# A change to a kernel

A Trainium2 kernel in Tile. Each change is traced through the code before it is run; then its result is given, and at the end why.

## The inputs

From the reference program:

~~~python
D_MODEL = 1024
BATCH = 1
SEQ = 512
DEPTH = 1
CTX_LEN = 256
GRID_W = 64
NORM_EPS = 1e-6
A_GROUPS = 8
A_WIDTH = 1024
A_GW = A_WIDTH // A_GROUPS
A_CHUNK = 128
B_HEADS = 8
B_HEAD_DIM = 128
B_WIDTH = B_HEADS * B_HEAD_DIM
B_CHUNK = 64
SHORT_CONV = 3
D_FF = 2816
FFN_CONV = 3
OFF_K = 0
OFF_V = OFF_K + B_WIDTH
OFF_BA = OFF_V + B_WIDTH
OFF_Q = OFF_BA + 4 * B_HEADS
OFF_Z = OFF_Q + B_WIDTH
OFF_U = OFF_Z + B_WIDTH
OFF_AV = OFF_U + A_WIDTH
OFF_GA = OFF_AV + A_WIDTH
OFF_GB = OFF_GA + D_MODEL
IN_COLS = OFF_GB + D_MODEL
STATE_COLS = OFF_Q
kernel_name = 'hybrid_gmlp_gdn_dit_block'
_first_inputs = setup_inputs
_narrow_inputs = setup_inputs
~~~

The reference program's inputs, by name, type and shape:

~~~text
x: float32 [1, 512, 1024]
c: float32 [1, 1024]
ctx: float32 [1, 256, 1024]
c_ctx: float32 [1024]
w_mod: float32 [1, 1024, 6144]
b_mod: float32 [1, 6144]
norm1_g: float32 [1, 1024]
w_in: float32 [1, 1024, 8224]
conv_qkv: float32 [1, 3, 3072]
a_log: float32 [1, 2, 8]
dt_bias: float32 [1, 2, 8]
onorm_g: float32 [1, 128]
w_proj_b: float32 [1, 1024, 1024]
a_ln_g: float32 [1, 1024]
a_ln_b: float32 [1, 1024]
a_ws: float32 [1, 8, 128, 128]
a_bs: float32 [1, 8, 128]
w_proj_a: float32 [1, 1024, 1024]
w_out: float32 [1, 1024, 1024]
norm2_g: float32 [1, 1024]
w_up: float32 [1, 1024, 5632]
ffn_conv_w: float32 [1, 3, 2816]
ffn_conv_b: float32 [1, 2816]
w_down: float32 [1, 2816, 1024]
final_g: float32 [1024]
~~~

## The kernel

This version passes the check below.

~~~python
from contextlib import ExitStack
import numpy as np
import concourse.bass as bass
import concourse.tile as tile
from concourse import mybir
from concourse._compat import with_exitstack
F32 = mybir.dt.float32
F32R = mybir.dt.float32r
AF = mybir.ActivationFunctionType
ALU = mybir.AluOpType
AX = mybir.AxisListType
PSUM = bass.MemoryType.PSUM
DRAM = bass.MemoryType.DRAM
P = 128
D = 1024
T = 512
TC = 256
H = 8
FF = 2816
NF = FF // P
EPS = 1e-6
V_COND = 0
V_BMOD = 16
V_N1 = 64
V_N2 = 72
V_LNG = 80
V_ON = 88
V_CQ = 89
V_FW = V_CQ + 72
V_FB = V_FW + 3 * NF
V_DTB = V_FB + NF
V_ALOG = V_DTB + 16
V_N = V_ALOG + 16
C_ID, C_LE, C_GT, C_LT, C_GE = range(5)
@with_exitstack
def block_kernel(ctx: ExitStack, tc: tile.TileContext, x, ctxin, vecs, consts, wmodA, wmodB, wk, wv, wq,
                 wba, wz, wu, wav, wga, wgb, wpa, wpb, wout, wup, wdn, aws, rows, out, dbg=None):
    nc = tc.nc
    dbg = dbg or {}
    mm = nc.tensor.matmul
    cst = ctx.enter_context(tc.tile_pool(name="cst", bufs=1))
    wp = ctx.enter_context(tc.tile_pool(name="wp", bufs=2))
    dram = ctx.enter_context(tc.tile_pool(name="dram", bufs=1, space=DRAM))
    psa = ctx.enter_context(tc.tile_pool(name="psa", bufs=3, space=PSUM))
    psp = ctx.enter_context(tc.tile_pool(name="psp", bufs=2, space=PSUM))
    pss = ctx.enter_context(tc.tile_pool(name="pss", bufs=3, space=PSUM))
    hxp = ctx.enter_context(tc.tile_pool(name="hxp", bufs=16))
    hop = ctx.enter_context(tc.tile_pool(name="hop", bufs=8))
    phase = ctx.enter_context(ExitStack())
    cur = {}
    def open_phase(name, bufs):
        cur["pool"] = phase.enter_context(tc.tile_pool(name=name, bufs=1, reuse_waits="tile"))
        cur["bufs"] = bufs
    def close_phase():
        phase.close()
    def pg(tag, name, dt=F32):
        return cur["pool"].tile([P, 512], dt, tag=tag, name=name, bufs=cur["bufs"][tag])
    def row(tag, name, dt=F32):
        return cur["pool"].tile([P, 1024], dt, tag=tag, name=name, bufs=cur["bufs"][tag])
    def hot(name, dt=F32):
        return hop.tile([P, 512], dt, tag="ho", name=name)
    def hxt(name):
        return hxp.tile([P, 512], F32R, tag="hx", name=name)
    def sm(shape, name, dt=F32):
        return cst.tile(shape, dt, tag=name, name=name)
    def acc(name):
        return psa.tile([P, 512], F32, tag="acc", name=name)
    def chb(name):
        return psp.tile([P, 512], F32, tag="pp", name=name)
    def scb(name):
        return pss.tile([P, 512], F32, tag="ps", name=name)
    def dump(name, ap):
        if name in dbg:
            nc.sync.dma_start(dbg[name], ap)
    vec = sm([P, V_N], "vec")
    nc.sync.dma_start(vec, vecs)
    cons = sm([P, 5, P], "cons")
    nc.sync.dma_start(cons, consts.rearrange("m p c -> p m c"))
    ident = cons[:, C_ID]
    ones = sm([P, P], "ones")
    nc.gpsimd.memset(ones, 1.0)
    trir = sm([P, 3, P], "trir", F32R)
    nc.vector.tensor_copy(trir, cons[:, C_GT:C_GE + 1])
    GTr, LTr, GEr = trir[:, 0], trir[:, 1], trir[:, 2]
    epsb = sm([P, 1], "epsb")
    nc.gpsimd.memset(epsb, EPS)
    condr = vec[:, V_COND:V_COND + 16]
    cond = sm([P, 8, 2], "cond")
    nc.scalar.activation(cond.rearrange("p a b -> p (a b)"), condr, AF.Silu)
    def split(dst_hi, dst_lo, src):
        nc.scalar.copy(dst_hi, src)
        nc.vector.tensor_tensor(dst_lo, src, dst_hi.bitcast(F32), op=ALU.subtract)
    def wload(src, n=1024, name="w"):
        raw = wp.tile([P, 1024], F32, tag="raw", name=f"{name}r", bufs=2)
        nc.sync.dma_start(raw[:, :n], src)
        hi = wp.tile([P, 1024], F32R, tag="hi", name=f"{name}h", bufs=2)
        lo = wp.tile([P, 1024], F32R, tag="lo", name=f"{name}l", bufs=2)
        split(hi[:, :n], lo[:, :n], raw[:, :n])
        return hi, lo
    def mm3(ps, lh, ll, rh, rl, start, stop):
        mm(ps, lhsT=lh, rhs=rh, start=start, stop=False)
        mm(ps, lhsT=lh, rhs=rl, start=False, stop=False)
        mm(ps, lhsT=ll, rhs=rh, start=False, stop=stop)
    def dense_cm(ps, w, act, m=P):
        wh, wl = w
        for k in range(8):
            mm3(ps, wh[:, k * m:(k + 1) * m], wl[:, k * m:(k + 1) * m], act(0, k), act(1, k), k == 0, k == 7)
    def dense_cm2(ps, w, act):
        wh, wl = w
        for i in range(2):
            cs = slice(i * 256, i * 256 + 256)
            for k in range(8):
                mm3(ps[:, cs], wh[:, k * P:(k + 1) * P], wl[:, k * P:(k + 1) * P], act(0, k)[:, cs], act(1, k)[:, cs], k == 0, k == 7)
    def dense_tm(pss_, ws, act, tt):
        for k0 in range(2):
            wh, wl = ws[k0]
            for ps, t in zip(pss_, tt):
                for j in range(4):
                    k = 4 * k0 + j
                    s = slice(j * 256, j * 256 + 256)
                    a, b = act(0, k)[:, t * P:(t + 1) * P], act(1, k)[:, t * P:(t + 1) * P]
                    mm(ps[:, :256], lhsT=a, rhs=wh[:, s], start=k == 0, stop=False)
                    mm(ps[:, :256], lhsT=a, rhs=wl[:, s], start=False, stop=False)
                    mm(ps[:, :256], lhsT=b, rhs=wh[:, s], start=False, stop=k == 7)
    open_phase("pa", {"u": 8, "va": 4, "m": 16, "junk": 1, "mod": 5, "macc": 2, "t": 3, "ga": 2, "wst": 2, "rw": 1, "e": 2, "u2": 2})
    AB = sm([P, 8, 4], "AB")
    def ab_tile(t, c, sh, sc):
        A, B = AB[:, t, c:c + 1], AB[:, t, 2 + c:3 + c]
        nc.vector.tensor_scalar(A, sc, vec[:, V_BMOD + 8 + t:V_BMOD + 9 + t], 1.0, op0=ALU.add, op1=ALU.add)
        nc.vector.tensor_scalar(A, A, vec[:, V_N1 + t:V_N1 + t + 1], None, op0=ALU.mult)
        nc.vector.tensor_scalar(B, sh, vec[:, V_BMOD + t:V_BMOD + t + 1], None, op0=ALU.add)
    def mod_load(q, s):
        tl = []
        for i in range(4):
            raw = row("mod", f"wm{q}{s}{i}")
            nc.sync.dma_start(raw.rearrange("p (k c) -> p k c", k=2), wmodA[i * 256:(i + 1) * 256, s * D + q * 512:s * D + q * 512 + 512].rearrange("(k p) c -> p k c", p=P))
            tl += [raw[:, :512], raw[:, 512:]]
        return tl
    def mod_pe(tls):
        mr = row("junk", "modr")
        for s in range(2):
            ps = chb(f"mod{s}")
            for k in range(8):
                mm(ps[:2], lhsT=cond[:, k], rhs=tls[s][k], start=k == 0, stop=k == 7)
            nc.scalar.copy(mr[:2, s * 512:s * 512 + 512], ps[:2])
        pt = scb("modt")
        for t in range(8):
            nc.tensor.transpose(pt[:, 2 * t:2 * t + 2], mr[:2, t * P:(t + 1) * P], ident[:2, :2])
        for t in range(4):
            for c in range(2):
                ab_tile(t, c, pt[:, 2 * t + c:2 * t + c + 1], pt[:, 8 + 2 * t + c:9 + 2 * t + c])
    def mod_dve(tls, c):
        ac_ = [pg("macc", f"macc{c}{s}") for s in range(2)]
        for k in range(8):
            for s in range(2):
                src = tls[s][k] if c == 0 else None
                if c:
                    if s == 0:
                        raw = row("mod", f"wmc{k}")
                        nc.sync.dma_start(raw.rearrange("p (s c) -> p s c", s=2), wmodA[k * P:(k + 1) * P].rearrange("p (s q c) -> p s q c", s=2, q=2)[:, :, 1])
                    src = raw[:, s * 512:s * 512 + 512]
                if k == 0:
                    nc.vector.tensor_scalar(ac_[s], src, cond[:, k, c:c + 1], None, op0=ALU.mult)
                else:
                    nc.vector.scalar_tensor_tensor(ac_[s], src, cond[:, k, c:c + 1], ac_[s], op0=ALU.mult, op1=ALU.add)
            yield
        pt = scb(f"modv{c}")
        for s in range(2):
            for t in range(4):
                mm(pt[:, 4 * s + t:4 * s + t + 1], lhsT=ac_[s][:, t * P:(t + 1) * P], rhs=ones[:, 0:1], start=True, stop=True)
        for t in range(4):
            ab_tile(4 + t, c, pt[:, t:t + 1], pt[:, 4 + t:5 + t])
    def rstd_of(ss, n, name):
        r = sm(list(ss.shape), name)
        nc.scalar.activation(r, ss, AF.Sqrt, scale=1.0 / n, bias=epsb)
        nc.vector.reciprocal(r, r)
        return r
    def normed_rows(src, nt, name, tag, jtag):
        ss = sm([P, nt], name + "ss")
        tl = []
        for t in range(nt):
            r = row(tag, f"{name}{t}")
            nc.sync.dma_start(r, src[t * P:(t + 1) * P])
            junk = row(jtag, f"{name}j{t}")
            nc.scalar.activation(junk, r, AF.Square, accum_out=ss[:, t:t + 1])
            tl.append(r)
        rs = rstd_of(ss, D, name + "rs")
        for t in range(nt):
            nc.vector.tensor_scalar(tl[t], tl[t], rs[:, t:t + 1], None, op0=ALU.mult)
        return tl
    def to_h(rows_, k, A, B, hi, lo, name, tag):
        n = len(rows_) * P
        ps = acc(name)
        for t, r in enumerate(rows_):
            nc.tensor.transpose(ps[:, t * P:(t + 1) * P], r[:, k * P:(k + 1) * P], ident)
        h = pg(tag, name + "f")
        nc.vector.tensor_scalar(h[:, :n], ps[:, :n], A, B, op0=ALU.mult, op1=ALU.add)
        nc.scalar.copy(hi, h[:, :n])
        nc.vector.tensor_tensor(lo, h[:, :n], hi.bitcast(F32), op=ALU.subtract)
    xr = normed_rows(x, 4, "x", "va", "junk")
    hx = [[], []]
    m0 = [mod_load(0, i) for i in range(2)]
    mod_pe(m0)
    m1 = [mod_load(1, i) for i in range(2)]
    for _ in mod_dve(m1, 0):
        pass
    for k in range(8):
        hi, lo = hxt(f"hxh{k}"), hxt(f"hxl{k}")
        to_h(xr, k, AB[:, k, 0:1], AB[:, k, 2:3], hi, lo, f"hx{k}", "t")
        hx[0].append(hi)
        hx[1].append(lo)
        dump(f"hx{k}", hi.bitcast(F32))
    del xr, m0, m1
    def ax(i, k):
        return hx[i][k]
    modv, gtd = [], {}
    def mod2():
        yield from mod_dve(None, 1)
        for s in range(4):
            a = row("u2", f"mac{s}")
            for k in range(8):
                raw = row("mod", f"wmb{s}{k}")
                nc.sync.dma_start(raw, wmodB[k * P:(k + 1) * P, s * D:(s + 1) * D])
                if k == 0:
                    nc.vector.tensor_scalar(a, raw, cond[:, k, 0:1], None, op0=ALU.mult)
                else:
                    nc.vector.scalar_tensor_tensor(a, raw, cond[:, k, 0:1], a, op0=ALU.mult, op1=ALU.add)
                if k < 7:
                    yield
            if s in (0, 3):
                brow = row("junk", f"brow{s}")
                nc.sync.dma_start(brow[0:1], rows[0:1, (2 + (s == 3)) * D:(3 + (s == 3)) * D])
                g = row("u2", f"gt{s}")
                for hh in range(2):
                    ps = chb(f"gtp{s}{hh}")
                    cs = slice(hh * 512, hh * 512 + 512)
                    mm(ps, lhsT=ones, rhs=a[:, cs], start=True, stop=False)
                    mm(ps, lhsT=ones[0:1, :], rhs=brow[0:1, cs], start=False, stop=True)
                    nc.scalar.copy(g[:, cs], ps)
                gtd[s] = dram.tile([P, D], F32, name=f"gtd{s}")
                nc.sync.dma_start(gtd[s], g)
            else:
                ps = chb(f"mp{s}")
                for t in range(8):
                    mm(ps[:, t:t + 1], lhsT=a[:, t * P:(t + 1) * P], rhs=ones[:, 0:1], start=True, stop=True)
                v = sm([P, 8], f"mv{s}")
                nc.vector.tensor_tensor(v, ps[:, :8], vec[:, V_BMOD + 16 + 8 * s:V_BMOD + 24 + 8 * s], op=ALU.add)
                modv.append(v)
            yield
    mod2s = mod2()
    def mod2_step(n=1):
        for _ in range(n):
            next(mod2s, None)
    va = [row("va", f"va{t}") for t in range(4)]
    vsum = sm([P, 4, 4], "vsum")
    for b in range(4):
        ws = [wload(wav[b, i]) for i in range(2)]
        avp = [(chb if t == 3 else acc)(f"av{b}{t}") for t in range(4)]
        dense_tm(avp, ws, ax, range(4))
        for t in range(4):
            ps = avp[t]
            nc.scalar.activation(va[t][:, b * 256:(b + 1) * 256], ps[:, :256], AF.Gelu_apprx_tanh, accum_out=vsum[:, t, b:b + 1])
        mod2_step(1)
    nmu = sm([P, 4], "nmu")
    nc.vector.tensor_reduce(nmu, vsum, axis=AX.X, op=ALU.add)
    nc.vector.tensor_scalar(nmu, nmu, -1.0 / D, None, op0=ALU.mult)
    vss = sm([P, 4], "vss")
    for t in range(4):
        junk = row("junk", f"vj{t}")
        nc.scalar.activation(junk, va[t], AF.Square, bias=nmu[:, t:t + 1], accum_out=vss[:, t:t + 1])
    vrs = rstd_of(vss, D, "vrs")
    for t in range(4):
        nc.vector.tensor_scalar(va[t], va[t], nmu[:, t:t + 1], vrs[:, t:t + 1], op0=ALU.add, op1=ALU.mult)
    dump("va0", va[0])
    ut = []
    for b in range(8):
        w = wload(wu[b])
        ps = acc(f"u{b}")
        dense_cm(ps, w, ax)
        u = pg("u", f"u{b}")
        nc.scalar.activation(u, ps, AF.Gelu_apprx_tanh)
        ut.append(u)
        mod2_step(1)
    dump("u0", ut[0])
    wst = [pg("wst", f"wst{i}") for i in range(2)]
    lnb = row("rw", "lnb")
    nc.sync.dma_start(lnb, rows[0:1, 0:D].broadcast_to([P, D]))
    bsr = row("junk", "bsr")
    nc.sync.dma_start(bsr[0:1], rows[0:1, D:2 * D])
    for i in range(2):
        raw = pg("t", f"aws{i}")
        nc.sync.dma_start(raw.rearrange("p (g j) -> p g j", g=4), aws[4 * i:4 * i + 4].rearrange("g i j -> i g j"))
        ps = chb(f"awt{i}")
        for g in range(4):
            nc.tensor.transpose(ps[:, g * P:(g + 1) * P], raw[:, g * P:(g + 1) * P], ident)
        nc.vector.tensor_copy(wst[i], ps)
    mh, ml = [], []
    for g in range(8):
        wg = wst[g // 4][:, (g % 4) * P:(g % 4 + 1) * P]
        pe = chb(f"E{g}")
        mm(pe[:, :P], lhsT=lnb[:, g * P:(g + 1) * P], rhs=wg, start=True, stop=False)
        mm(pe[:, :P], lhsT=ones[0:1, :], rhs=bsr[0:1, g * P:(g + 1) * P], start=False, stop=True)
        e = pg("e", f"e{g}")
        nc.vector.tensor_copy(e[:, :P], pe[:, :P])
        ps = chb(f"sp{g}")
        for n in range(4):
            mm(ps[:, n * P:(n + 1) * P], lhsT=va[n][:, g * P:(g + 1) * P], rhs=wg, start=True, stop=True)
        m = pg("t", f"m{g}")
        nc.vector.scalar_tensor_tensor(m.rearrange("p (n i) -> p n i", n=4), ps.rearrange("p (n i) -> p n i", n=4),
                                       vec[:, V_LNG + g:V_LNG + g + 1], e[:, None, :P].broadcast_to([P, 4, P]), op0=ALU.mult, op1=ALU.add)
        nc.vector.tensor_tensor(m, m, ut[g], op=ALU.mult)
        hi, lo = pg("m", f"mh{g}", F32R), pg("m", f"ml{g}", F32R)
        split(hi, lo, m)
        mh.append(hi)
        ml.append(lo)
    dump("m0", mh[0].bitcast(F32))
    del ut, va
    yad = dram.tile([8, P, T], F32, name="yad")
    def gate_a(b):
        ga = pg("ga", f"ga{b}")
        w = wload(wga[b])
        ps = acc(f"ga{b}")
        dense_cm(ps, w, ax)
        nc.scalar.activation(ga, ps, AF.Sigmoid)
        w = wload(wpa[b])
        ps = acc(f"pa{b}")
        dense_cm(ps, w, lambda i, k: (mh, ml)[i][k])
        nc.vector.tensor_tensor(ga, ps, ga, op=ALU.mult)
        nc.scalar.dma_start(yad[b], ga)
        mod2_step(4)
    for b in range(5):
        gate_a(b)
    cr = normed_rows(ctxin, 2, "c", "va", "junk")
    hch = [hot(f"hch{i}", F32R) for i in range(4)]
    hcl = [hot(f"hcl{i}", F32R) for i in range(4)]
    def ac(i, k):
        return (hch, hcl)[i][k // 2][:, (k % 2) * TC:(k % 2 + 1) * TC]
    for k in range(8):
        to_h(cr, k, AB[:, k, 1:2], AB[:, k, 3:4], ac(0, k), ac(1, k), f"hc{k}", "t")
    del cr
    nea = sm([P, 16], "nea")
    nc.scalar.activation(nea, vec[:, V_ALOG:V_ALOG + 16], AF.Exp)
    nc.vector.tensor_scalar(nea, nea, -1.0, None, op0=ALU.mult)
    wbt = wload(wba, 256, "wba")
    class Gates:
        pass
    def gates(act, nt, name):
        n = nt * 8
        G = Gates()
        G.nt = nt
        ps = acc(name + "ba")
        dense_cm(ps[:32, :nt * P], wbt, act, m=32)
        bc = pg("t", name + "bc")
        nc.scalar.copy(bc[:32, :nt * P], ps[:32, :nt * P])
        pt = chb(name + "bt")
        for t in range(nt):
            nc.tensor.transpose(pt[:, t * 32:(t + 1) * 32], bc[:32, t * P:(t + 1) * P], ident[:32, :32])
        ba = sm([P, 32, nt], name + "bat")
        nc.vector.tensor_copy(ba, pt[:, :nt * 32].rearrange("p (t c) -> p c t", c=32))
        beta = sm([P, 16, nt], name + "be")
        nc.scalar.activation(beta, ba[:, 0:16], AF.Sigmoid)
        G.beta = beta.rearrange("p (d h) t -> p d (h t)", d=2)
        g = sm([P, 16, nt], name + "g")
        q = sm([P, 16, nt], name + "q")
        y = sm([P, 16, nt], name + "y")
        nc.vector.tensor_tensor(g, ba[:, 16:32], vec[:, V_DTB:V_DTB + 16, None].broadcast_to([P, 16, nt]), op=ALU.add)
        nc.vector.scalar_tensor_tensor(q, g, -1.0, g, op0=ALU.mult, op1=ALU.min)
        nc.scalar.activation(y, q, AF.Exp)
        nc.vector.tensor_scalar(q, y, 2.0, None, op0=ALU.add)
        nc.vector.reciprocal(q, q)
        nc.vector.tensor_tensor(y, y, q, op=ALU.mult)
        nc.vector.tensor_tensor(q, y, y, op=ALU.mult)
        z = sm([P, 16, nt], name + "z")
        nc.vector.tensor_scalar(z, q, 1.0 / 19, None, op0=ALU.mult)
        for c in (17, 15, 13, 11, 9, 7, 5, 3):
            nc.vector.scalar_tensor_tensor(z, z, 1.0 / c, q, op0=ALU.add, op1=ALU.mult)
        nc.vector.scalar_tensor_tensor(z, z, 1.0, y, op0=ALU.add, op1=ALU.mult)
        nc.vector.tensor_scalar(z, z, 2.0, None, op0=ALU.mult)
        nc.vector.scalar_tensor_tensor(g, g, 0.0, z, op0=ALU.max, op1=ALU.add)
        nc.vector.tensor_tensor(g, g, nea[:, :, None].broadcast_to([P, 16, nt]), op=ALU.mult)
        gf = g.rearrange("p (d h) t -> p d (h t)", d=2)
        ghi = sm([P, 2, n], name + "gh", F32R)
        glo = sm([P, 2, n], name + "gl")
        nc.vector.tensor_copy(ghi, gf)
        nc.vector.tensor_tensor(glo, gf, ghi.bitcast(F32), op=ALU.subtract)
        G.ghi, G.glo = ghi.bitcast(F32), glo
        pe = chb(name + "ex")
        for i, (m, d) in enumerate(((C_LE, 0), (C_GE, 1), (C_GT, 0), (C_LT, 1))):
            mm(pe[:, i * n:(i + 1) * n], lhsT=cons[:, m], rhs=gf[:, d], start=True, stop=True)
        mm(pe[:, 4 * n:6 * n], lhsT=ones, rhs=gf.rearrange("p d n -> p (d n)"), start=True, stop=True)
        ex = sm([P, 6, n], name + "exs")
        nc.scalar.activation(ex.rearrange("p a n -> p (a n)"), pe[:, :6 * n], AF.Exp)
        G.egc, G.egd, G.ege = ex[:, 0:2], ex[:, 2:4], ex[:, 4:6]
        G.ssk, G.ssq = sm([P, n], name + "ssk"), sm([P, n], name + "ssq")
        G.rk = sm([P, n], name + "rk")
        G.sneg = sm([P, 2, n], name + "sneg")
        G.s = sm([P, 2, n], name + "s")
        G.coef = sm([P, n], name + "coef")
        dump(name + "g", g)
        dump(name + "be", beta)
        return G
    GX = gates(ax, 4, "x")
    GC = gates(ac, 2, "c")
    for b in range(5, 8):
        gate_a(b)
    mod2_step(99)
    B2, A2 = modv
    nc.vector.scalar_tensor_tensor(A2, A2, 1.0, vec[:, V_N2:V_N2 + 8], op0=ALU.add, op1=ALU.mult)
    del mh, ml
    close_phase()
    open_phase("pd", {"kq": 8, "v": 2, "tok": 8, "mat": 8, "yb": 2, "xv": 1, "gr": 3, "gm": 2, "cv": 2})
    def conv(ps, j, dst, n, name):
        y = pg("cv", name)
        nc.scalar.activation(y[:, :n], ps[:, :n], AF.Copy, scale=vec[:, V_CQ + 24 + j:V_CQ + 25 + j])
        nc.vector.scalar_tensor_tensor(y[:, 1:n], ps[:, :n - 1], vec[:, V_CQ + j:V_CQ + j + 1], y[:, 1:n], op0=ALU.mult, op1=ALU.add)
        nc.vector.scalar_tensor_tensor(y[:, :n - 1], ps[:, 1:n], vec[:, V_CQ + 48 + j:V_CQ + 49 + j], y[:, :n - 1], op0=ALU.mult, op1=ALU.add)
        nc.scalar.activation(dst, y[:, :n], AF.Silu)
    class Unit:
        pass
    def project(heads, act, n, with_q, name):
        per = 512 // n
        units = []
        for u0 in range(0, len(heads), per):
            U = Unit()
            U.hs = heads[u0:u0 + per]
            for nm, wsrc, off in (("k", wk, 0), ("q", wq, 16), ("v", wv, 8))[:]:
                if nm == "q" and not with_q:
                    continue
                dst = pg("v" if nm == "v" else "kq", f"{name}{nm}{u0}")
                for i, h in enumerate(U.hs):
                    w = wload(wsrc[h])
                    ps = acc(f"{name}{nm}{h}")
                    dense_cm(ps[:, :n], w, act)
                    conv(ps, off + h, dst[:, i * n:(i + 1) * n], n, f"{name}cv{h}")
                setattr(U, nm, dst)
            units.append(U)
        return units
    def sumsq(ps, dst, name):
        sq = pg("gr", name)
        for i in range(4):
            nc.scalar.activation(sq[:, i * P:(i + 1) * P], ps[:, i * P:(i + 1) * P], AF.Square, accum_out=dst[:, i:i + 1])
    def tr4(src, name):
        ps = chb(name)
        for i in range(4):
            nc.tensor.transpose(ps[:, i * P:(i + 1) * P], src[:, i * P:(i + 1) * P], ident)
        return ps
    def p3(ap, a=4):
        return ap.rearrange("p (a b) -> p a b", a=a)
    def delta_prep(units, G, with_q, name):
        nt = G.nt
        c0 = units[0].hs[0] * nt
        gs = slice(c0, c0 + 8)
        for i, U in enumerate(units):
            U.c = slice(c0 + 4 * i, c0 + 4 * i + 4)
            ps = tr4(U.k, f"{name}kt{i}")
            U.kt = pg("tok", f"{name}ktok{i}")
            nc.scalar.copy(U.kt, ps)
            sumsq(ps, G.ssk[:, U.c], f"{name}sk{i}")
            if with_q:
                ps = tr4(U.q, f"{name}qt{i}")
                sumsq(ps, G.ssq[:, U.c], f"{name}sq{i}")
        ve = nc.vector
        ve.tensor_scalar(G.rk[:, gs], G.ssk[:, gs], EPS, None, op0=ALU.add)
        ve.reciprocal(G.ssk[:, gs], G.rk[:, gs])
        nc.scalar.activation(G.rk[:, gs], G.rk[:, gs], AF.Sqrt)
        for d in range(2):
            ve.tensor_tensor(G.s[:, d, gs], G.beta[:, d, gs], G.ssk[:, gs], op=ALU.mult)
        ve.tensor_scalar(G.sneg[:, :, gs], G.s[:, :, gs], -1.0, None, op0=ALU.mult)
        ve.tensor_tensor(G.coef[:, gs], G.egc[:, 1, gs], G.s[:, 1, gs], op=ALU.mult)
        YF, YB, XB = row("mat", f"{name}YF"), row("yb", f"{name}YB"), row("mat", f"{name}XB")
        KQ = [row("mat", f"{name}KQ{d}") for d in range(2)] if with_q else None
        comp = cur["pool"].tile([P, 16, 32], F32, tag="comp", name=f"{name}comp", bufs=1)
        nc.gpsimd.memset(XB, 0.0)
        for i, U in enumerate(units):
            ps = tr4(U.v, f"{name}vt{i}")
            U.vf = pg("tok", f"{name}vf{i}")
            for s in range(4):
                sl = slice(s * P, s * P + P)
                nc.scalar.activation(U.vf[:, sl], ps[:, sl], AF.Copy, scale=G.rk[:, c0 + 4 * i + s:c0 + 4 * i + s + 1])
            del U.v
            def gamma(lhs, mask, d, nm):
                ps = chb(f"{name}{nm}{i}")
                for q, g in enumerate((G.ghi, G.glo)):
                    r = pg("gr", f"{name}{nm}r{i}{q}", F32R)
                    nc.gpsimd.tensor_tensor(p3(r), cons[:, mask:mask + 1].broadcast_to([P, 4, P]),
                                            g[:, d, U.c, None].broadcast_to([P, 4, P]), op=ALU.mult)
                    mm(ps, lhsT=lhs, rhs=r, start=q == 0, stop=q == 1)
                gm = pg("gm", f"{name}{nm}m{i}")
                nc.scalar.activation(gm, ps, AF.Exp)
                return gm
            s8 = slice(i * 512, i * 512 + 512)
            g0 = chb(f"{name}G0{i}")
            for s in range(4):
                sl = slice(s * P, s * P + P)
                mm(g0[:, sl], lhsT=U.k[:, sl], rhs=U.k[:, sl], start=True, stop=True)
            gf = gamma(GTr, C_LE, 0, "gf")
            for s in range(4):
                sl = slice(s * P, s * P + P)
                c = c0 + 4 * i + s
                ve.scalar_tensor_tensor(YF[:, i * 512 + s * P:i * 512 + s * P + P], g0[:, sl], G.sneg[:, 0, c:c + 1], gf[:, sl], op0=ALU.mult, op1=ALU.mult)
            gb2 = gamma(GEr, C_LT, 1, "gc")
            for s in range(4):
                sl = slice(s * P, s * P + P)
                c = c0 + 4 * i + s
                ve.scalar_tensor_tensor(YB[:, i * 512 + s * P:i * 512 + s * P + P], g0[:, sl], G.sneg[:, 1, c:c + 1], gb2[:, sl], op0=ALU.mult, op1=ALU.mult)
            if with_q:
                kq0 = chb(f"{name}KQ0{i}")
                for s in range(4):
                    sl = slice(s * P, s * P + P)
                    mm(kq0[:, sl], lhsT=U.k[:, sl], rhs=U.q[:, sl], start=True, stop=True)
                ve.tensor_tensor(KQ[0][:, s8], kq0, gf, op=ALU.mult)
                gb1 = gamma(LTr, C_GE, 1, "gb")
                ve.tensor_tensor(KQ[1][:, s8], kq0, gb1, op=ALU.mult)
                for d, sg in ((0, 1), (1, -1)):
                    nc.gpsimd.affine_select(out=p3(KQ[d][:, s8]), in_=p3(KQ[d][:, s8]), pattern=[[0, 4], [sg, P]],
                                            compare_op=ALU.is_ge, fill=0.0, base=0, channel_multiplier=-sg)
            nc.gpsimd.affine_select(out=p3(YF[:, s8]), in_=p3(YF[:, s8]), pattern=[[0, 4], [1, P]],
                                    compare_op=ALU.is_gt, fill=0.0, base=0, channel_multiplier=-1)
            for d, Y in enumerate((YF, YB)):
                Y3 = p3(Y[:, s8])
                for b in range(4):
                    bs = slice(32 * b, 32 * b + 32)
                    nc.gpsimd.affine_select(out=comp[bs, d * 8 + 4 * i:d * 8 + 4 * i + 4], in_=Y3[bs, :, bs], pattern=[[0, 4], [1, 32]],
                                            compare_op=ALU.is_gt, fill=0.0, base=0, channel_multiplier=-1)
        sc = dram.tile([64, 1024], F32, tag="sc", name=f"{name}sc", bufs=2)
        nc.sync.dma_start(sc.rearrange("(m b) (r c) -> (b r) m c", b=4, c=32), comp)
        pr = cur["pool"].tile([64, 32, 32], F32, tag="pr", name=f"{name}pr", bufs=1)
        nc.sync.dma_start(pr.rearrange("q r c -> q (r c)"), sc)
        nc.vector.memset(pr.rearrange("q r c -> q (r c)")[:, ::33], 1.0)
        for k in range(30, 0, -1):
            tmp = cur["pool"].tile([64, 256], F32, tag="tmp", name=f"{name}t{k}", bufs=2)
            n = 31 - k
            t3 = tmp[:, :k * n].rearrange("q (r c) -> q r c", r=k)
            ve.tensor_tensor(t3, pr[:, 0:k, k:k + 1].broadcast_to([64, k, n]), pr[:, k:k + 1, k + 1:32].broadcast_to([64, k, n]), op=ALU.mult)
            ve.tensor_tensor(pr[:, 0:k, k + 1:32], pr[:, 0:k, k + 1:32], t3, op=ALU.add)
        sc2 = dram.tile([64, 1024], F32, tag="sc2", name=f"{name}sc2", bufs=2)
        nc.sync.dma_start(sc2, pr.rearrange("q r c -> q (r c)"))
        c2 = cur["pool"].tile([P, 16, 32], F32, tag="c2", name=f"{name}c2", bufs=1)
        nc.sync.dma_start(c2, sc2.rearrange("(m b) (r c) -> (b r) m c", b=4, c=32))
        cT = cur["pool"].tile([P, 16, 32], F32, tag="cT", name=f"{name}cT", bufs=1)
        ve.transpose(cT.rearrange("p m c -> p (m c)"), c2.rearrange("p m c -> p (m c)"))
        XV = pg("xv", f"{name}XV")
        nc.gpsimd.memset(XV, 0.0)
        YF3, YB3, XB3, XV3 = p3(YF, 8), p3(YB, 8), p3(XB, 8), p3(XV, 8)
        dump(name + "YF", YF)
        dump(name + "c2", c2)
        Fm, Bm = slice(0, 8), slice(8, 16)
        zt = cur["pool"].tile([P, 16, 32], F32, tag="zt", name=f"{name}zt", bufs=1)
        pz = [scb(f"{name}pz{j}") for j in range(2)]
        for j in range(2):
            a, b = 2 * j, 2 * j + 1
            sa, sb = slice(32 * a, 32 * a + 32), slice(32 * b, 32 * b + 32)
            for m in range(16):
                Y3 = YF3 if m < 8 else YB3
                mm(pz[j][sb, m * 32:m * 32 + 32], lhsT=Y3[sa, m % 8, sb], rhs=cT[sa, m], start=True, stop=True)
            nc.scalar.copy(zt[sb].rearrange("p m c -> p (m c)"), pz[j][sb])
        px = [scb(f"{name}px{j}") for j in range(2)]
        for j in range(2):
            a, b = 2 * j, 2 * j + 1
            sa, sb = slice(32 * a, 32 * a + 32), slice(32 * b, 32 * b + 32)
            for m in range(16):
                ms = slice(m * 32, m * 32 + 32)
                fwd = m < 8
                if fwd or j == 1:
                    mm(px[j][sa, ms], lhsT=zt[sb, m], rhs=c2[sb, m], start=True, stop=True)
                if (not fwd) or j == 0:
                    mm(px[j][sb, ms], lhsT=c2[sb, m], rhs=zt[sb, m], start=True, stop=True)
            p16 = px[j].rearrange("p (m c) -> p m c", m=16)
            ve.tensor_copy(YF3[sa, :, sb], p16[sa, Fm])
            nc.scalar.copy(XB3[sb, :, sa], p16[sb, Bm])
            if j == 0:
                ve.tensor_copy(XV3[sb, :, 0:32], p16[sb, Fm])
            else:
                ve.tensor_copy(XV3[sa, :, 32:64], p16[sa, Bm])
        for b in range(4):
            bs = slice(32 * b, 32 * b + 32)
            nc.scalar.copy(YF3[bs, :, bs], c2[bs, Fm])
            nc.scalar.copy(XB3[bs, :, bs], cT[bs, Bm])
            lb = slice(32 * (b % 2), 32 * (b % 2) + 32)
            ve.tensor_copy(XV3[bs, :, lb], cT[bs, Fm] if b < 2 else c2[bs, Bm])
        lo64, hi64 = slice(0, 64), slice(64, 128)
        z2 = [YB3[:, :, 0:64], YB3[:, :, 64:128]]
        for d in range(2):
            pz2 = scb(f"{name}pz2{d}")
            for s in range(8):
                mm(pz2[hi64, s * 64:s * 64 + 64], lhsT=(YF3, YB3)[d][lo64, s, hi64], rhs=XV3[lo64, s] if d == 0 else XB3[lo64, s, lo64], start=True, stop=True)
            (nc.scalar.copy if d == 0 else ve.tensor_copy)(z2[d][hi64], p3(pz2, 8)[hi64])
        for d in range(2):
            px2 = scb(f"{name}px2{d}")
            for s in range(8):
                ss = slice(s * 64, s * 64 + 64)
                if d == 0:
                    mm(px2[lo64, ss], lhsT=z2[d][hi64, s], rhs=YF3[hi64, s, hi64], start=True, stop=True)
                else:
                    mm(px2[hi64, ss], lhsT=XV3[hi64, s], rhs=z2[d][hi64, s], start=True, stop=True)
            if d == 0:
                nc.scalar.copy(YF3[lo64, :, hi64], p3(px2, 8)[lo64])
            else:
                ve.tensor_copy(XB3[hi64, :, lo64], p3(px2, 8)[hi64])
        dump(name + "XF", YF)
        dump(name + "XB", XB)
        return (YF3, XB3), KQ
    SS = {}
    def small(tag, name, bufs):
        return cur["pool"].tile([P, P], F32, tag=tag, name=name, bufs=bufs)
    def scan(units, G, X, KQ, name, opages=None):
        nt = G.nt
        heads = [(U, i, h) for U in units for i, h in enumerate(U.hs)]
        h0 = heads[0][2]
        for step in range(nt):
            for (U, i, h) in heads:
                for d in range(2):
                    t = step if d == 0 else nt - 1 - step
                    nm = f"{name}{h}{d}{t}"
                    gsl = (h - h0) * nt + t
                    sl = slice((i * nt + t) * P, (i * nt + t + 1) * P)
                    c = h * nt + t
                    cc = slice(c, c + 1)
                    S = SS.get((h, d))
                    v = U.vf[:, sl]
                    if d == 1:
                        v = small("vb", nm + "vb", 3)
                        nc.gpsimd.tensor_scalar(v, U.vf[:, sl], G.s[:, 1, cc], None, op0=ALU.mult)
                    kd = small("kd", nm + "kd", 3)
                    nc.gpsimd.tensor_scalar(kd, U.kt[:, sl], G.egd[:, d, cc], None, op0=ALU.mult)
                    pA = scb(nm + "A")
                    ks, qs, ow, ds = (pA[:, j * P:(j + 1) * P] for j in range(4))
                    if S is not None:
                        mm(ks, lhsT=U.k[:, sl], rhs=S, start=True, stop=True)
                        R = small("R", nm + "R", 3)
                        coef = G.egc[:, 0, cc] if d == 0 else G.coef[:, cc]
                        nc.vector.scalar_tensor_tensor(R, ks, coef, v, op0=ALU.mult, op1=ALU.subtract)
                        if KQ is not None:
                            mm(qs, lhsT=U.q[:, sl], rhs=S, start=True, stop=True)
                    else:
                        R = v
                    mm(ks, lhsT=X[d][:, gsl], rhs=R, start=True, stop=True)
                    w = small("w", nm + "w", 3)
                    if d == 0:
                        nc.scalar.activation(w, ks, AF.Copy, scale=(G.s if S is None else G.sneg)[:, 0, cc])
                    else:
                        nc.scalar.activation(w, ks, AF.Copy, scale=1.0 if S is None else -1.0)
                    if KQ is None or step < nt - 1:
                        mm(ds, lhsT=kd, rhs=w, start=True, stop=True)
                        S2 = small("S", nm + "S", 20)
                        if S is None:
                            nc.vector.tensor_copy(S2, ds)
                        else:
                            nc.vector.scalar_tensor_tensor(S2, S, G.ege[:, d, cc], ds, op0=ALU.mult, op1=ALU.add)
                        SS[(h, d)] = S2
                    if KQ is not None:
                        mm(ow, lhsT=KQ[d][:, gsl * P:(gsl + 1) * P], rhs=w, start=True, stop=True)
                        o = opages[h][:, t * P:(t + 1) * P]
                        if step < nt // 2:
                            nc.scalar.activation(o, qs, AF.Copy, scale=G.egc[:, d, cc])
                        else:
                            nc.vector.scalar_tensor_tensor(o, qs, G.egc[:, d, cc], o, op0=ALU.mult, op1=ALU.add)
                        nc.vector.tensor_tensor(o, ow, o, op=ALU.add)
    for g in range(2):
        units = project(list(range(4 * g, 4 * g + 4)), ac, TC, False, f"c{g}")
        X, _ = delta_prep(units, GC, False, f"c{g}")
        scan(units, GC, X, None, f"cs{g}")
    for h in range(2):
        for d in range(2):
            dump(f"S{h}{d}", SS[(h, d)])
    op = {}
    for g in range(4):
        units = project([2 * g, 2 * g + 1], ax, T, True, f"x{g}")
        X, KQ = delta_prep(units, GX, True, f"x{g}")
        for h in (2 * g, 2 * g + 1):
            op[h] = hot(f"o{h}")
        scan(units, GX, X, KQ, f"xs{g}", op)
    dump("o0", op[0])
    zt = []
    for b in range(8):
        w = wload(wz[b])
        ps = acc(f"z{b}")
        dense_cm(ps, w, ax)
        if b % 2 == 0:
            z2_ = row("mat", f"z{b}")
        z = z2_[:, (b % 2) * 512:(b % 2 + 1) * 512]
        nc.scalar.activation(z, ps, AF.Silu)
        zt.append(z)
    gb = []
    for b in range(8):
        w = wload(wgb[b])
        ps = acc(f"gb{b}")
        dense_cm(ps, w, ax)
        g = pg("kq", f"gb{b}")
        nc.scalar.activation(g, ps, AF.Sigmoid)
        gb.append(g)
    del hx
    oz = [[], []]
    for h in range(8):
        sq = pg("gr", f"osq{h}")
        nc.scalar.activation(sq, op[h], AF.Square)
        ms = sm([P, 4], f"oms{h}")
        nc.vector.tensor_reduce(ms, p3(sq), axis=AX.X, op=ALU.add)
        dq = sm([P, 4], f"odq{h}")
        nc.vector.tensor_scalar(dq, GX.ssq[:, 4 * h:4 * h + 4], EPS, P * EPS, op0=ALU.add, op1=ALU.mult)
        nc.vector.scalar_tensor_tensor(ms, ms, 1.0 / P, dq, op0=ALU.mult, op1=ALU.add)
        nc.scalar.activation(ms, ms, AF.Sqrt)
        nc.vector.reciprocal(ms, ms)
        nc.vector.tensor_tensor(p3(op[h]), p3(op[h]), ms[:, :, None].broadcast_to([P, 4, P]), op=ALU.mult)
        ps = tr4(op[h], f"ozt{h}")
        nc.vector.scalar_tensor_tensor(zt[h], ps, vec[:, V_ON:V_ON + 1], zt[h], op0=ALU.mult, op1=ALU.mult)
        hi, lo = hxt(f"ozh{h}"), hxt(f"ozl{h}")
        split(hi, lo, zt[h])
        oz[0].append(hi)
        oz[1].append(lo)
        del op[h]
    dump("oz0", oz[0][0].bitcast(F32))
    yy = [[], []]
    for b in range(8):
        w = wload(wpb[b])
        ps = acc(f"pb{b}")
        dense_cm(ps, w, lambda i, k: oz[i][k])
        ya = pg("cv", f"ya{b}")
        nc.sync.dma_start(ya, yad[b])
        nc.vector.tensor_tensor(gb[b], ps, gb[b], op=ALU.mult)
        nc.vector.tensor_tensor(ya, ya, gb[b], op=ALU.add)
        hi = pg("tok", f"yh{b}", F32R)
        if b % 2 == 0:
            yl2 = row("mat", f"yl{b}", F32R)
        lo = yl2[:, (b % 2) * 512:(b % 2 + 1) * 512]
        split(hi, lo, ya)
        yy[0].append(hi)
        yy[1].append(lo)
    del oz, gb
    dump("y0", yy[0][0].bitcast(F32))
    gt1 = row("yb", "gt1")
    nc.sync.dma_start(gt1, gtd[0])
    x2 = []
    ss2, rs2 = sm([P, 4], "ss2"), sm([P, 4], "rs2")
    x2d = dram.tile([4, P, D], F32, name="x2d")
    h2 = [[hxt(f"h2{i}{k}") for k in range(8)] for i in "hl"]
    for hf in range(2):
        tt = (2 * hf, 2 * hf + 1)
        for t in tt:
            r = row("mat", f"x2{t}")
            nc.sync.dma_start(r, x[t * P:(t + 1) * P])
            x2.append(r)
        for b in range(4):
            ws = [wload(wout[b, i]) for i in range(2)]
            bs = slice(b * 256, b * 256 + 256)
            wop = [acc(f"wo{b}{t}") for t in tt]
            dense_tm(wop, ws, lambda i, k: yy[i][k], tt)
            for ps, t in zip(wop, tt):
                tmp = pg("cv", f"wot{b}{t}")
                nc.vector.tensor_tensor(tmp[:, :256], ps[:, :256], gt1[:, bs], op=ALU.mult)
                nc.vector.tensor_tensor(x2[t][:, bs], x2[t][:, bs], tmp[:, :256], op=ALU.add)
        for t in tt:
            dump(f"x2{t}", x2[t])
            nc.sync.dma_start(x2d[t], x2[t])
            jk = row("mat", f"x2j{t}")
            nc.scalar.activation(jk, x2[t], AF.Square, accum_out=ss2[:, t:t + 1])
            nc.scalar.activation(rs2[:, t:t + 1], ss2[:, t:t + 1], AF.Sqrt, scale=1.0 / D, bias=epsb)
            nc.vector.reciprocal(rs2[:, t:t + 1], rs2[:, t:t + 1])
            nc.vector.tensor_scalar(x2[t], x2[t], rs2[:, t:t + 1], None, op0=ALU.mult)
        cs = slice(hf * 256, hf * 256 + 256)
        for k in range(8):
            to_h([x2[t] for t in tt], k, A2[:, k:k + 1], B2[:, k:k + 1], h2[0][k][:, cs], h2[1][k][:, cs], f"h2{hf}{k}", "cv")
    del yy
    del x2
    close_phase()
    open_phase("pf", {"x2": 4, "j": 3, "g": 36, "t": 3, "gt": 1})
    gx = [[], []]
    for f in range(NF):
        w = wload(wup[f])
        ps = acc(f"fa{f}")
        (dense_cm2 if f < 2 else dense_cm)(ps, w, lambda i, k: h2[i][k])
        a = pg("t", f"fa{f}")
        a3, s3 = p3(a, 8), p3(ps, 8)
        nc.scalar.activation(a, ps, AF.Identity, scale=vec[:, V_FW + NF + f:V_FW + NF + f + 1], bias=vec[:, V_FB + f:V_FB + f + 1])
        nc.vector.scalar_tensor_tensor(a3[:, :, 1:], s3[:, :, :-1], vec[:, V_FW + f:V_FW + f + 1], a3[:, :, 1:], op0=ALU.mult, op1=ALU.add)
        nc.vector.scalar_tensor_tensor(a3[:, :, :-1], s3[:, :, 1:], vec[:, V_FW + 2 * NF + f:V_FW + 2 * NF + f + 1], a3[:, :, :-1], op0=ALU.mult, op1=ALU.add)
        nc.scalar.activation(a, a, AF.Gelu_apprx_tanh)
        w = wload(wup[NF + f])
        ps = acc(f"fb{f}")
        (dense_cm2 if f < 2 else dense_cm)(ps, w, lambda i, k: h2[i][k])
        nc.vector.tensor_tensor(a, ps, a, op=ALU.mult)
        hi, lo = (hot(f"g{i}{f}", F32R) if f < 4 else pg("g", f"g{i}{f}", F32R) for i in "hl")
        split(hi, lo, a)
        gx[0].append(hi)
        gx[1].append(lo)
    del h2
    gt2, fg = row("gt", "gt2"), row("j", "fg")
    nc.sync.dma_start(gt2, gtd[3])
    x2 = [row("x2", f"x2r{t}") for t in range(4)]
    for t in range(4):
        nc.sync.dma_start(x2[t], x2d[t])
    nc.sync.dma_start(fg, rows[0:1, 4 * D:5 * D].broadcast_to([P, D]))
    ss3 = sm([P, 4], "ss3")
    for b in range(4):
        bs = slice(b * 256, b * 256 + 256)
        last = b == 3
        pss4 = [(chb if t == 3 else acc if b % 2 == 0 else scb)(f"dn{b}{t}") for t in range(4)]
        def down(t, k0, wh, wl, nk):
            for j in range(nk):
                k = k0 + j
                s = slice(j * 256, j * 256 + 256)
                a, c = gx[0][k][:, t * P:(t + 1) * P], gx[1][k][:, t * P:(t + 1) * P]
                mm(pss4[t][:, :256], lhsT=a, rhs=wh[:, s], start=k == 0, stop=False)
                mm(pss4[t][:, :256], lhsT=a, rhs=wl[:, s], start=False, stop=False)
                mm(pss4[t][:, :256], lhsT=c, rhs=wh[:, s], start=False, stop=k == NF - 1)
        ws = []
        for k0 in range(0, NF, 4):
            nk = min(4, NF - k0)
            w = wload(wdn[b, :, k0 * 256:(k0 + nk) * 256], nk * 256)
            for t in range(4):
                down(t, k0, *w, nk)
        for t in range(4):
            tmp = pg("t", f"dnt{b}{t}")
            nc.vector.tensor_tensor(tmp[:, :256], pss4[t][:, :256], gt2[:, bs], op=ALU.mult)
            nc.vector.tensor_tensor(x2[t][:, bs], x2[t][:, bs], tmp[:, :256], op=ALU.add)
    for t in range(4):
        j = row("j", f"fj{t}")
        nc.scalar.activation(j, x2[t], AF.Square, accum_out=ss3[:, t:t + 1])
        r = sm([P, 1], f"rs3{t}")
        nc.scalar.activation(r, ss3[:, t:t + 1], AF.Sqrt, scale=1.0 / D, bias=epsb)
        nc.vector.reciprocal(r, r)
        nc.vector.scalar_tensor_tensor(j, x2[t], r, fg, op0=ALU.mult, op1=ALU.mult)
        nc.sync.dma_start(out[t * P:(t + 1) * P], j)
def _cm(w):
    k, n = w.shape
    return w.reshape(k // P, P, n // P, P).transpose(2, 1, 0, 3).reshape(n // P, P, k)
def _tm(w):
    k, n = w.shape
    return w.reshape(2, 4, P, n // 256, 256).transpose(3, 0, 2, 1, 4).reshape(n // 256, 2, P, 1024)
def _ch(v):
    return v.reshape(-1, P).T
def layout(i):
    a = {}
    w_in = i["w_in"][0]
    wm = i["w_mod"][0]
    a["x"] = i["x"][0]
    a["ctxin"] = i["ctx"][0]
    vecs = np.zeros((P, V_N), np.float32)
    vecs[:, V_COND:V_COND + 16:2] = _ch(i["c"][0])
    vecs[:, V_COND + 1:V_COND + 16:2] = _ch(i["c_ctx"])
    vecs[:, V_BMOD:V_BMOD + 48] = _ch(i["b_mod"][0])
    vecs[:, V_N1:V_N1 + 8] = _ch(i["norm1_g"][0])
    vecs[:, V_N2:V_N2 + 8] = _ch(i["norm2_g"][0])
    vecs[:, V_LNG:V_LNG + 8] = _ch(i["a_ln_g"][0])
    vecs[:, V_ON] = i["onorm_g"][0]
    vecs[:, V_CQ:V_CQ + 72] = _ch(i["conv_qkv"][0])
    vecs[:, V_FW:V_FW + 3 * NF] = _ch(i["ffn_conv_w"][0])
    vecs[:, V_FB:V_FB + NF] = _ch(i["ffn_conv_b"][0])
    vecs[:, V_DTB:V_DTB + 16] = i["dt_bias"][0].reshape(-1)
    vecs[:, V_ALOG:V_ALOG + 16] = i["a_log"][0].reshape(-1)
    a["vecs"] = vecs
    r = np.arange(P)
    a["consts"] = np.stack([r[:, None] == r, r[:, None] <= r, r[:, None] > r, r[:, None] < r, r[:, None] >= r]).astype(np.float32)
    a["wmodA"] = wm[:, :2048]
    a["wmodB"] = wm[:, 2048:]
    off = {"wk": 0, "wv": 1024, "wq": 2080, "wz": 3104, "wu": 4128, "wav": 5152, "wga": 6176, "wgb": 7200}
    for n in ("wk", "wv", "wq", "wz", "wu", "wav", "wga", "wgb"):
        s = w_in[:, off[n]:off[n] + 1024]
        a[n] = _tm(s) if n == "wav" else _cm(s)
    a["wba"] = w_in[:, 2048:2080].reshape(8, P, 32).transpose(1, 0, 2).reshape(P, 256)
    a["wpa"] = _cm(i["w_proj_a"][0])
    a["wpb"] = _cm(i["w_proj_b"][0])
    a["wout"] = _tm(i["w_out"][0])
    a["wup"] = _cm(i["w_up"][0])
    a["wdn"] = i["w_down"][0].reshape(NF, P, 4, 256).transpose(2, 1, 0, 3).reshape(4, P, NF * 256)
    a["aws"] = i["a_ws"][0]
    bm = i["b_mod"][0]
    a["rows"] = np.concatenate([i["a_ln_b"][0], i["a_bs"][0].reshape(-1), bm[2048:3072], bm[5120:6144], i["final_g"]])[None]
    return {k: np.ascontiguousarray(v) for k, v in a.items()}
_ORDER = ["x", "ctxin", "vecs", "consts", "wmodA", "wmodB", "wk", "wv", "wq", "wba", "wz", "wu", "wav", "wga", "wgb",
          "wpa", "wpb", "wout", "wup", "wdn", "aws", "rows"]
def kernel(**inputs):
    import concourse.bacc as _bacc
    from concourse.bass_utils import run_bass_kernel_spmd as _run
    arrays = layout({k: np.asarray(v) for k, v in inputs.items()})
    nc = _bacc.Bacc("TRN2", target_bir_lowering=False, num_devices=1)
    args = [nc.dram_tensor(n, arrays[n].shape, mybir.dt.from_np(arrays[n].dtype), kind="ExternalInput").ap() for n in _ORDER]
    o = nc.dram_tensor("out", (T, D), F32, kind="ExternalOutput").ap()
    with tile.TileContext(nc) as tc:
        block_kernel(tc, *args, o)
    r = _run(nc, [arrays], core_ids=[0])
    return r.results[0]["out"].reshape(1, T, D)
~~~

## The check

Each version is built for the chip and then run in the instruction-level simulator with its race detector on. The run must end, and the outputs must be finite and agree with the reference within bounds. A version can fail by a data race, a semaphore race, a deadlock, NaN or inf, wrong values, a read of memory that it has not written, or a refusal by the build. The simulator fills memory that was never written with NaN and refuses most reads of bytes that still belong to an earlier tile. Tile gives a tile its slot at its first write; tiles of one tag take their slots in the order in which the code first writes them, while other ready work may be reordered; a deadlock over slots is found when the kernel is built. The race detector takes semaphore waits and drains, with what follows from them, as order. Queue order serves between TensorE's matmuls and transposes, except in the row-tile case below; on another engine it does not order a compute instruction's write after an earlier compute instruction's read, whatever the distance. It also counts as data races, when nothing orders them, two engines on one PSUM bank and 32-partition quadrant, reads included; two matmuls from different row tiles of one tiling mode into one bank and quadrant; and two Pool instructions in which different Q7 cores both read or both write the same 16 partitions, the cores being counted from each operand's start partition. A wait on an engine's compute instruction covers its earlier compute instructions. Most reads of SBUF or PSUM bytes last written under another tensor's name are refused, padding included.

## Change 1, to the kernel above

~~~diff
--- before.py
+++ after.py
@@ -202,9 +202,10 @@
     m0 = [mod_load(0, i) for i in range(2)]
     mod_pe(m0)
     m1 = [mod_load(1, i) for i in range(2)]
-    for _ in mod_dve(m1, 0):
-        pass
     for k in range(8):
+        if k == 4:
+            for _ in mod_dve(m1, 0):
+                pass
         hi, lo = hxt(f"hxh{k}"), hxt(f"hxl{k}")
         to_h(xr, k, AB[:, k, 0:1], AB[:, k, 2:3], hi, lo, f"hx{k}", "t")
         hx[0].append(hi)
@@ -734,21 +735,23 @@
     ss2, rs2 = sm([P, 4], "ss2"), sm([P, 4], "rs2")
     x2d = dram.tile([4, P, D], F32, name="x2d")
     h2 = [[hxt(f"h2{i}{k}") for k in range(8)] for i in "hl"]
-    for hf in range(2):
+    def w_out_block(hf, b):
         tt = (2 * hf, 2 * hf + 1)
-        for t in tt:
-            r = row("mat", f"x2{t}")
-            nc.sync.dma_start(r, x[t * P:(t + 1) * P])
-            x2.append(r)
-        for b in range(4):
-            ws = [wload(wout[b, i]) for i in range(2)]
-            bs = slice(b * 256, b * 256 + 256)
-            wop = [acc(f"wo{b}{t}") for t in tt]
-            dense_tm(wop, ws, lambda i, k: yy[i][k], tt)
-            for ps, t in zip(wop, tt):
-                tmp = pg("cv", f"wot{b}{t}")
-                nc.vector.tensor_tensor(tmp[:, :256], ps[:, :256], gt1[:, bs], op=ALU.mult)
-                nc.vector.tensor_tensor(x2[t][:, bs], x2[t][:, bs], tmp[:, :256], op=ALU.add)
+        if b == 0:
+            for t in tt:
+                r = row("mat", f"x2{t}")
+                nc.sync.dma_start(r, x[t * P:(t + 1) * P])
+                x2.append(r)
+        ws = [wload(wout[b, i]) for i in range(2)]
+        bs = slice(b * 256, b * 256 + 256)
+        wop = [acc(f"wo{b}{t}") for t in tt]
+        dense_tm(wop, ws, lambda i, k: yy[i][k], tt)
+        for ps, t in zip(wop, tt):
+            tmp = pg("cv", f"wot{b}{t}")
+            nc.vector.tensor_tensor(tmp[:, :256], ps[:, :256], gt1[:, bs], op=ALU.mult)
+            nc.vector.tensor_tensor(x2[t][:, bs], x2[t][:, bs], tmp[:, :256], op=ALU.add)
+    def norm2(hf):
+        tt = (2 * hf, 2 * hf + 1)
         for t in tt:
             dump(f"x2{t}", x2[t])
             nc.sync.dma_start(x2d[t], x2[t])
@@ -757,13 +760,24 @@
             nc.scalar.activation(rs2[:, t:t + 1], ss2[:, t:t + 1], AF.Sqrt, scale=1.0 / D, bias=epsb)
             nc.vector.reciprocal(rs2[:, t:t + 1], rs2[:, t:t + 1])
             nc.vector.tensor_scalar(x2[t], x2[t], rs2[:, t:t + 1], None, op0=ALU.mult)
+    def h2_half(hf):
         cs = slice(hf * 256, hf * 256 + 256)
         for k in range(8):
-            to_h([x2[t] for t in tt], k, A2[:, k:k + 1], B2[:, k:k + 1], h2[0][k][:, cs], h2[1][k][:, cs], f"h2{hf}{k}", "cv")
+            to_h([x2[t] for t in (2 * hf, 2 * hf + 1)], k, A2[:, k:k + 1], B2[:, k:k + 1], h2[0][k][:, cs], h2[1][k][:, cs], f"h2{hf}{k}", "cv")
+    for b in range(4):
+        w_out_block(0, b)
+    w_out_block(1, 0)
+    norm2(0)
+    w_out_block(1, 1)
+    w_out_block(1, 2)
+    h2_half(0)
+    w_out_block(1, 3)
+    norm2(1)
+    h2_half(1)
     del yy
     del x2
     close_phase()
-    open_phase("pf", {"x2": 4, "j": 3, "g": 36, "t": 3, "gt": 1})
+    open_phase("pf", {"x2": 4, "j": 4, "g": 36, "t": 3, "gt": 1})
     gx = [[], []]
     for f in range(NF):
         w = wload(wup[f])
@@ -790,7 +804,8 @@
     for t in range(4):
         nc.sync.dma_start(x2[t], x2d[t])
     nc.sync.dma_start(fg, rows[0:1, 4 * D:5 * D].broadcast_to([P, D]))
-    ss3 = sm([P, 4], "ss3")
+    ss3 = sm([P, 4, 2], "ss3")
+    junk3 = row("j", "junk3")
     for b in range(4):
         bs = slice(b * 256, b * 256 + 256)
         last = b == 3
@@ -806,21 +821,41 @@
         ws = []
         for k0 in range(0, NF, 4):
             nk = min(4, NF - k0)
-            w = wload(wdn[b, :, k0 * 256:(k0 + nk) * 256], nk * 256)
-            for t in range(4):
-                down(t, k0, *w, nk)
+            src = wdn[b, :, k0 * 256:(k0 + nk) * 256]
+            if not last:
+                w = wload(src, nk * 256)
+                for t in range(4):
+                    down(t, k0, *w, nk)
+            elif k0 >= 16:
+                ws.append((k0, *wload(src, nk * 256), nk))
+            else:
+                raw = wp.tile([P, 1024], F32, tag="raw", name=f"dl{k0}", bufs=2)
+                nc.sync.dma_start(raw, src)
+                for j in range(2):
+                    hi, lo = hxt(f"dlh{k0}{j}"), hxt(f"dll{k0}{j}")
+                    split(hi, lo, raw[:, j * 512:j * 512 + 512])
+                    ws.append((k0 + 2 * j, hi, lo, 2))
         for t in range(4):
+            if last:
+                for w in ws:
+                    down(t, *w)
             tmp = pg("t", f"dnt{b}{t}")
             nc.vector.tensor_tensor(tmp[:, :256], pss4[t][:, :256], gt2[:, bs], op=ALU.mult)
             nc.vector.tensor_tensor(x2[t][:, bs], x2[t][:, bs], tmp[:, :256], op=ALU.add)
-    for t in range(4):
-        j = row("j", f"fj{t}")
-        nc.scalar.activation(j, x2[t], AF.Square, accum_out=ss3[:, t:t + 1])
-        r = sm([P, 1], f"rs3{t}")
-        nc.scalar.activation(r, ss3[:, t:t + 1], AF.Sqrt, scale=1.0 / D, bias=epsb)
-        nc.vector.reciprocal(r, r)
-        nc.vector.scalar_tensor_tensor(j, x2[t], r, fg, op0=ALU.mult, op1=ALU.mult)
-        nc.sync.dma_start(out[t * P:(t + 1) * P], j)
+            if b == 2:
+                nc.scalar.activation(junk3[:, :768], x2[t][:, :768], AF.Square, accum_out=ss3[:, t, 0:1])
+            if not last:
+                continue
+            nc.scalar.activation(junk3[:, 768:], x2[t][:, bs], AF.Square, accum_out=ss3[:, t, 1:2])
+            r = sm([P, 1], f"rs3{t}")
+            nc.vector.tensor_tensor(r, ss3[:, t, 0:1], ss3[:, t, 1:2], op=ALU.add)
+            nc.scalar.activation(r, r, AF.Sqrt, scale=1.0 / D, bias=epsb)
+            nc.vector.reciprocal(r, r)
+            j = row("j", f"fj{t}")
+            for q in range(2):
+                qs = slice(q * 512, q * 512 + 512)
+                nc.vector.scalar_tensor_tensor(j[:, qs], x2[t][:, qs], r, fg[:, qs], op0=ALU.mult, op1=ALU.mult)
+                (nc.sync if q == 0 else nc.scalar).dma_start(out[t * P:(t + 1) * P, qs], j[:, qs])
 def _cm(w):
     k, n = w.shape
     return w.reshape(k // P, P, n // P, P).transpose(2, 1, 0, 3).reshape(n // P, P, k)
~~~

### Trace

**Step 1. The diff, hunk by hunk.**
- Hunk 1: `mod_dve(m1, 0)` moves from before the `hx` loop to the head of trip k == 4. It touches `AB` columns 4..7, tags `mod`, `macc`, and the PSUM tag `ps`.
- Hunk 2: the `hf` loop is split into `w_out_block(hf, b)` and `norm2(hf)`. Tags `mat`, `cv`, `acc`, `raw`, `hi`, `lo`.
- Hunk 3: `h2_half(hf)` is split off, and the calls become (0,0..3), (1,0), `norm2(0)`, (1,1), (1,2), `h2_half(0)`, (1,3), `norm2(1)`, `h2_half(1)`. Tag `j` goes from 3 to 4 in phase `pf`.
- Hunk 4: `ss3` becomes [P, 4, 2], and `junk3` is added on tag `j`.
- Hunk 5: the last `b` of the down projection keeps its weights in `hx` tiles and runs token tile by token tile. The final norm moves inside, and its stores are split over two queues.

**Step 2. Is `AB` written before each read in the moved `mod_dve`?**
Trips k = 0..3 read `AB[:, k, 0:1]` and `AB[:, k, 2:3]`. `mod_pe(m0)` runs `ab_tile(t, c, ...)` for t = 0..3 and c = 0, 1, so those columns exist. Trip 4 first exhausts the generator, whose end is `ab_tile(4 + t, c, ...)` for t = 0..3, c = 0. Trips 4..7 then read columns 4..7. The c == 1 columns 4..7 still come from `mod2`, as before.

**Step 3. Slots in hunk 1.**
`mod` has 5 slots and `m1` has 8 raw tiles. At k = 0 and 1 the generator reads tile 0 (s = 0) and tile 4 (s = 1), which is the fifth. Tile 5 takes tile 0's slot after k = 1, and it is first needed at k = 2. The tiles written in trips 0..3 use `t`, `acc` and `hx`, which `mod_dve` does not take. No wait runs backwards here.

**Step 4. Occupancy of `mat` in hunks 2 and 3.**
`open_phase("pd", {... "mat": 8 ...})` is not altered. The writers of `mat` tiles, in code order from the `pb` loop on, are:
- `yl2 = row("mat", f"yl{b}", F32R)` at b = 0, 2, 4, 6: 4 tiles. They hold `yy[1]`, which `dense_tm` reads as `act(1, k)` for all k = 0..7 in every `w_out_block`. Their last reader is therefore block (1,3).
- `w_out_block(0, 0)`: `x20`, `x21`, making 6 live. Their last reader is `h2_half(0)`, which transposes them.
- `w_out_block(1, 0)`: `x22`, `x23`, making 8 live.
- `norm2(0)`: `jk = row("mat", f"x2j{t}")`, for t = 0. This line lies between the two hunks and is unchanged. It is a ninth tile.

The earlier `z` tiles are finished: `split(hi, lo, zt[h])` is their last reader, and it precedes the `pb` matmuls. So at `x2j0` the eight slots are held by yl ×4 and x20..x23.

**Step 5. Which of the eight can be released before `x2j0` is written?**
- x20, x21: released after the transposes of `h2_half(0)`. Those read `x2[t]` after `tensor_scalar(x2[t], x2[t], rs2...)`. `rs2` comes from `ss2`, and `ss2[:, t:t + 1]` is the `accum_out` of the very activation that writes `jk`. So this release follows the write of `x2j0`.
- x22, x23: read by `norm2(1)` and `h2_half(1)`, later still. `x22` is also updated by the additions in block (1,3).
- yl ×4: released after the matmuls of block (1,3). The question is whether those can run ahead of `x2j0`.

**Step 6. Can block (1,3) run early?**
Its data inputs are `yy` and freshly loaded weights, so the operands alone would allow it. Its output is `wop = [acc(f"wo{b}{t}") for t in tt]` on tag `acc`, with 3 slots. Between block (1,2) and block (1,3) the code writes eight further `acc` tiles, since `to_h` does `ps = acc(name)` for k = 0..7 in `h2_half(0)`. Tiles of one tag are first written in code order, so `wo32` (b = 3, t = 2) follows the first write of `h20k` for all eight k. Each of those first writes is a transpose of the normalised x20.

The cycle is: write of `x2j0` → needs a `mat` slot → earliest release is yl after block (1,3) → its `acc` tiles follow the `h2_half(0)` `acc` tiles → their transposes need normalised x20 → `rs2` → `ss2` from the write of `x2j0`.

**Step 7. Could another order break the cycle?**
`x2j0` might take its slot before x22 or x23. Code order on tag `mat` puts the DMA writes of x22 and x23, in `w_out_block(1, 0)`, before `norm2(0)`, so it may not. The old order had x20, x21 and yl as 6 live tiles when `x2j0` came, and x22 and x23 were written after both junk tiles were done. Then `x2j2` could take the slot of x20, freed by the completed first half. The new order removes exactly that slack. `yl` cannot end sooner: for (1,3) the third matmul of `dense_tm` uses `b`, the `act(1, k)` operand, up to k = 7.

**Step 8. The remaining hunks, briefly.**
`j`: `fg`, `junk3`, `fj0`, `fj1` fill 4 slots; `fj2` waits for the stores of `fj0`, which depend on nothing later. The added 4 KiB leaves `pf` at x2 16 + j 16 + g 72 + t 6 + gt 4 = 114 KiB, below `pa` at 122 KiB.

`hx`: for `last`, k0 = 0, 4, 8, 12 give 2 × 2 tiles each, 16 in all, equal to the 16 slots; the `h2` tiles in them end with the up projection. Chunks k0 = 16 and 20 use both `hi` and `lo` slots. Tile widths agree: nk = 2 in a 512-wide tile, s up to 512.

`down` orders k from 0 to 21 for each t, so start and stop fall on k == 0 and k == 21. `ss3[:, t, 0:1]` covers 768 columns after b == 2 and `[:, t, 1:2]` the last 256, both written before the add. The two half stores cover all 1024 columns.

**Step 9. Weighing.**
The slot cycle on `mat` and `acc` involves no race of timing. It exists on every schedule that keeps each tag's order of first writes, and it is met when the kernel is built, before any value is computed. Nothing in the other hunks fails. The forecast is a deadlock over slots at `x2j0`.

Verdict before the run: it deadlocks (chance of passing: 4 in 100).

### Result

The version deadlocked.

~~~text
DeadlockException: Deadlock detected!
Tile x2j0_9005 (needed by I-9006, InstActivation from kernel.py::759) is waiting for a slot of tag 'mat' of pool 'pd' (bufs=8); all of that tag's slots are held by x20_8656, x21_8658, x22_8932, x23_8934, yl0_8363, yl2_8440, yl4_8517, yl6_8594.
Tile wh_9350 (needed by I-9352, InstTensorCopy from kernel.py::91) is waiting for a slot of tag 'hi' of pool 'wp' (bufs=2); all of that tag's slots are held by wh_9210, wh_9216.
Tile wr_9468 (needed by I-9469, InstDMACopy from kernel.py::95) is waiting for a slot of tag 'raw' of pool 'wp' (bufs=2); all of that tag's slots are held by wr_9348, wr_9408.
If the tiles on a line above must be live at the same time, raise bufs= for their tag or give some of them another tag.
  line 914, in kernel: with tile.TileContext(nc) as tc:
~~~

## Trying a fix

Steps 4 to 6 found this cycle: I-9006 first writes x2j0_9005, with mat's bufs=8 held by x20 to x23 and yl0 to yl6. wh_9350 and wr_9468 queue behind it. Moving norm2(0) after w_out_block(1, 0) caused it; the scratch needs a slot outside mat: yb has one.

~~~diff
--- before.py
+++ after.py
@@ -756,5 +756,5 @@
             dump(f"x2{t}", x2[t])
             nc.sync.dma_start(x2d[t], x2[t])
-            jk = row("mat", f"x2j{t}")
+            jk = row("yb", f"x2j{t}")
             nc.scalar.activation(jk, x2[t], AF.Square, accum_out=ss2[:, t:t + 1])
             nc.scalar.activation(rs2[:, t:t + 1], ss2[:, t:t + 1], AF.Sqrt, scale=1.0 / D, bias=epsb)
~~~

Four yl and four x2 tiles exactly fill mat, whose z tiles are finished. In yb, gt1 keeps one of two slots; the last YB frees the other, and the four junk tiles pass through it, each with only its own activation. Widths agree and no space is added. The risk is a fault in the later hunks, such as the hx reuse in the down projection, that the deadlock hid; their counts fit, so a pass is likely. Chance of passing: 91 in 100.

The patched version passed the check.

The pass confirms that moving the junk tiles to `yb` cures the deadlock and that no later hunk fails the check; the patched version was not run on a chip. No order of the change is taken back. While `gt1` is live the junk tiles have one `yb` slot between them; `x2j2` and `x2j3` come after the last uses of `gt1` in code order, so either slot may serve them, and the try's claim that all four pass through one slot is not shown. `mat` keeps no spare slot while the four yl and four x2 tiles are live. That `wh_9350` and `wr_9468` "queue behind it" is likely but not printed: the message names only their tags' holders. No hunk was tested alone.

## Why change 1 failed

The deciding rule is that tiles of one tag are first written in code order, as the stated check says, and that a tile keeps its slot until its last use. Before the change, x22 and x23 were loaded only after the first half's two junk tiles, so 6 live tiles plus 2 junk tiles fitted the 8 `mat` slots. That late loading was all that protected the unchanged `jk` line.

On a chip. The build stops while the instructions are being ordered, so no program exists and nothing reaches a chip.

The trace in hindsight. The forecast was right, and steps 4 to 6 decided it and hold. The recounts hold: `pf` sums to 114 KiB and `pa` to 122, and the last down block takes 16 `hx` tiles. The pass of the patched version, which changes only the junk tile's tag, shows no fault in the moved `mod_dve`, tag `j` or the `hx` weights of steps 2, 3 and 8, though none was tested alone. The `acc` order in step 6 rests on the stated first-write rule and is not named in the message.

To carry over. When a software-pipelining reorder moves a later stage's loads ahead of an earlier stage's scratch tile, recount the live tiles of their shared tag at that scratch write. Then check whether any holder can be released without the scratch result, following first-write order on the PSUM tag too.
